# A change to a kernel

A Trainium2 kernel in Tile for eight cores. Each change is traced through the code before it is run; then its result is given, and at the end why.

## The inputs

From the reference program:

~~~python
D_MODEL = 1024
BATCH = 1
SEQ = 1024
DEPTH = 1
CHUNK = 64
Q_BLOCK = 128
A_HEADS = 8
A_HEAD_DIM = 64
A_WIDTH = A_HEADS * A_HEAD_DIM
IDX_HEADS = 4
IDX_DIM = 64
TOPK_MAX = 256
REL_BUCKETS = 32
REL_MAX_DIST = 128
SSM_GROUPS = 16
SSM_GROUP_CH = 16
SSM_WIDTH = SSM_GROUPS * SSM_GROUP_CH
SSM_STATE = 64
DT_MIN = 0.001
DT_MAX = 0.1
MEM_TOKENS = 256
MEM_HEADS = 4
MEM_HEAD_DIM = 64
MEM_WIDTH = MEM_HEADS * MEM_HEAD_DIM
N_BRANCHES = 3
FFN_DIM = 2816
NORM_EPS = 1e-6
IN_SPLITS = (A_WIDTH, A_HEAD_DIM, A_HEAD_DIM, IDX_HEADS * IDX_DIM, IDX_DIM, IDX_HEADS,
             SSM_WIDTH, MEM_WIDTH, N_BRANCHES * D_MODEL)
W_IN_COLS = (A_WIDTH + 2 * A_HEAD_DIM + IDX_HEADS * IDX_DIM + IDX_DIM + IDX_HEADS
             + SSM_WIDTH + MEM_WIDTH + N_BRANCHES * D_MODEL)
kernel_name = 'hybrid_dsa_s5_memory_macaron_block'
~~~

The reference program's inputs, by name, type and shape, before any split over the cores:

~~~text
x: bfloat16 [1, 1024, 1024]
mem: bfloat16 [1, 256, 1024]
ffn1_norm: bfloat16 [1, 1024]
ffn1_w_in: bfloat16 [1, 1024, 5632]
ffn1_w_out: bfloat16 [1, 2816, 1024]
mix_norm: bfloat16 [1, 1024]
w_in: bfloat16 [1, 1024, 4548]
a_q_gain: bfloat16 [1, 64]
a_k_gain: bfloat16 [1, 64]
rel_bias: bfloat16 [32, 8]
w_o_a: bfloat16 [1, 512, 1024]
ssm_lambda_re: bfloat16 [1, 16, 64]
ssm_lambda_im: bfloat16 [1, 16, 64]
ssm_log_dt: bfloat16 [1, 16]
ssm_b_re: bfloat16 [1, 16, 64, 16]
ssm_b_im: bfloat16 [1, 16, 64, 16]
ssm_c_re: bfloat16 [1, 16, 16, 64]
ssm_c_im: bfloat16 [1, 16, 16, 64]
ssm_d: bfloat16 [1, 256]
w_glu: bfloat16 [1, 256, 2048]
mem_norm: bfloat16 [1, 1024]
w_mem_kv: bfloat16 [1, 1024, 512]
m_q_gain: bfloat16 [1, 64]
m_k_gain: bfloat16 [1, 64]
w_o_m: bfloat16 [1, 256, 1024]
w_out: bfloat16 [1, 1024, 1024]
ffn2_norm: bfloat16 [1, 1024]
ffn2_w_in: bfloat16 [1, 1024, 5632]
ffn2_w_out: bfloat16 [1, 2816, 1024]
final_norm: bfloat16 [1, 1024]
~~~

## The kernel

This version passes the check below. Parts that the changes do not touch are left out, as marked.

~~~python
import numpy as np
import ml_dtypes
import concourse.bass as bass
from concourse import mybir
from concourse.libnrt import get_dma_mask_from_physical, logical_to_physical_core_id, PhysicalAddress
F32 = mybir.dt.float32
BF = mybir.dt.bfloat16
F16 = mybir.dt.float16
FR = mybir.dt.float32r
I32 = mybir.dt.int32
A = mybir.AluOpType
AF = mybir.ActivationFunctionType
AX = mybir.AxisListType.X
GROUP = [list(range(8))]
EPS = 1e-6
HID = 1408
NJ = 11
FW = 2176
TWO_PI = 6.283185307179586
NB = 12
def input_shard_spec():
    return {
        "x": (None, ("core_a", "core_b"), None),
        "ffn1_w_out": (None, "hbm", None),
        "ffn2_w_out": (None, "hbm", None),
    }
def _bucket_onehot():
    starts = [0, 1, 2, 3, 4, 5, 6, 7, 8, 12, 16, 23, 32, 46, 64, 91]
    oh = np.zeros((32, FW), np.float32)
    for j in range(2047):
        rel = j - 1023
        b = int(np.searchsorted(starts, abs(rel), side="right")) - 1
        oh[b + (16 if rel > 0 else 0), j] = 1.0
    return oh.astype(ml_dtypes.bfloat16)
def _ssm_mask():
    m = np.zeros((128, 8, 128), np.float32)
    for i in range(8):
        for p in range(128):
            g = (2 * i + (p >= 64)) % 8
            m[p, i, 16 * g:16 * g + 16] = 1.0
    return m.astype(ml_dtypes.bfloat16)
def _core_tables():
    lim = np.zeros((8, 128, 1), np.float32)
    ex = np.zeros((8, 128, 16), np.float32)
    for c in range(8):
        t = 128 * c + 127 - np.arange(128)
        lim[c, :, 0] = (t // 64 + 1) * 64
        for j in range(8):
            if j < c:
                ex[c, :, j] = 128 * (c - 1 - j)
                ex[c, :, 8 + j] = 1.0
    return np.concatenate([lim, ex], axis=2)
def _pair_send(tc, c, dst, src, sem):
    for arm in tc.SwitchCoreId([mybir.EngineType.Pool], n=128):
        tgt = arm.logical - arm.logical % 8 + ((arm.logical % 8) ^ 1)
        tp = logical_to_physical_core_id(tgt, arm.node_id_4)
        pa = PhysicalAddress.from_phys(tp % 128, node_id=arm.node_id_4)
        mask = get_dma_mask_from_physical(int(arm) % 128, tp % 128)
        c.remote_dma(dst, src, remote_sem=sem, pid=pa.pnc, routing_id=pa.rid, dma_engine_mask=mask)
        c.wait_inc(sem, bin(mask).count("1"), acquire=[dst])
def _pair_exchange(tc, dst, src, stream):
    with tc.collective(replica_groups=GROUP, shared_outs=[dst], sems=1, stream=stream) as c:
        _pair_send(tc, c, dst, src, c.sems[0])
def _all_gather(tc, dst, src, stream):
    with tc.collective(replica_groups=GROUP, shared_outs=[dst], sems=1, stream=stream) as c:
        inc = c.remote_dma_broadcast_einops(dst, src, remote_sem=c.sems[0], repeat="R p f -> S p R f")
        c.wait_inc(c.sems[0], inc, acquire=[dst])
def kernel(tc, ins, outs, dbg=None):
    nc = tc.nc
    V, S, P, T, D = nc.vector, nc.scalar, nc.gpsimd, nc.tensor, nc.sync
    pid = nc.partition_id()
    par = pid & 1
    def dump(name, ap):
        if dbg is not None and name in dbg:
            D.dma_start(out=dbg[name][:, :], in_=ap)
    w1 = ins["ffn1_w_in"][0]
    w2 = ins["ffn2_w_in"][0]
    wo1 = ins["ffn1_w_out"][0]
    wo2 = ins["ffn2_w_out"][0]
    win = ins["w_in"][0]
    fscr = nc.dram_tensor("bias_scr", [8, FW], BF, kind="Internal")
    import contextlib
    es = contextlib.ExitStack()
    with es:
# ... lines 85 to 89 left out
        def big(name, dt=F32, n=1024):
            return pa.tile([128, n], dt, name=name, tag="A")
        def bank(name, dt=F32, n=512):
            return pb.tile([128, n], dt, name=name, tag="B")
        def bankc(name, dt=F32, n=512):
            return pc_.tile([128, n], dt, name=name, tag="C")
        def chunk(shape, name):
            return wp.tile(shape, BF, name=name, tag="w")
        def gain_row(name, pool):
            t = pool.tile([128, 1024], BF, name="g_" + name)
            D.dma_start(out=t[:], in_=bass.AP(ins[name], 0, [[0, 128], [1, 1024]]))
            return t
        idf = cp.tile([128, 128], F32, name="idf")
        P.memset(idf[:], 1.0)
        P.affine_select(out=idf[:], in_=idf[:], pattern=[[-1, 128]], compare_op=A.is_equal, fill=0.0,
                        base=0, channel_multiplier=1)
        jf = cp.tile([128, 128], F32, name="jf")
        P.memset(jf[:], 1.0)
        P.affine_select(out=jf[:], in_=jf[:], pattern=[[1, 128]], compare_op=A.is_equal, fill=0.0,
                        base=-127, channel_multiplier=1)
        idh = cp.tile([128, 128], F16, name="idh")
        V.tensor_copy(idh[:], idf[:])
        jh = cp.tile([128, 128], F16, name="jh")
        V.tensor_copy(jh[:], jf[:])
        idb = cp.tile([128, 128], BF, name="idb")
        V.tensor_copy(idb[:], idf[:])
        ones = cp.tile([128, 128], F32, name="ones")
        V.memset(ones[:], 1.0)
        mhalf = cp.tile([128, 16], F32, name="mhalf")
        V.memset(mhalf[:], -0.5)
        def rstd_of(ss, n, k, name):
            v = cp.tile([128, k], F32, name=name + "_v")
            V.tensor_scalar(out=v[:], in0=ss, scalar1=1.0 / n, scalar2=EPS, op0=A.mult, op1=A.add)
            r = cp.tile([128, k], F32, name=name + "_r")
            P.tensor_tensor(out=r[:], in0=v[:], in1=mhalf[:, 0:k], op=A.pow)
            return r
        def rbcast(pool, r, k, name):
            dg = pool.tile([128, k, 128], F32, name=name + "_dg")
            for i in range(k):
                V.tensor_scalar(out=dg[:, i, :], in0=idf[:], scalar1=r[:, i:i + 1], scalar2=None, op0=A.mult)
            ps = bankc(name + "_bp")
            T.matmul(ps[:, 0:k * 128], lhsT=ones[:], rhs=dg[:].rearrange("p a b -> p (a b)"), start=True, stop=True)
            rb = pool.tile([128, k * 128], F32, name=name + "_rb")
            S.copy(rb[:], ps[:, 0:k * 128])
            return rb
        def norm_T(pool, xt, gc, out, name):
            ss = pool.tile([128, 2], F32, name=name + "_ss")
            sq = pool.tile([128, 1024], BF, name=name + "_sq", tag="sq1", bufs=2)
            S.activation(out=sq[:], in_=xt[:, 0, :], func=AF.Square, accum_out=ss[:, 0:1])
            sq = pool.tile([128, 1024], BF, name=name + "_sq", tag="sq1", bufs=2)
            V.scalar_tensor_tensor(out=sq[:], in0=xt[:, 1, :], scalar=1.0, in1=xt[:, 1, :], op0=A.mult,
                                   op1=A.mult, accum_out=ss[:, 1:2])
            r = rstd_of(ss[:], 1024, 2, name)
            tps = []
            for q in range(2):
                tp = bank(name + "_tp", BF, 1024)
                for k in range(4):
                    for a in range(2):
                        o = (k * 2 + a) * 128
                        T.transpose(tp[:, o:o + 128], xt[:, a, (q * 4 + k) * 128:(q * 4 + k) * 128 + 128], idb[:])
                tps.append(tp)
            rb = rbcast(pool, r, 2, name)
            for k in range(8):
                V.scalar_tensor_tensor(out=out[:, k, :], in0=tps[k // 4][:, (k % 4) * 256:(k % 4) * 256 + 256],
                                       scalar=gc[:, k:k + 1], in1=rb[:], op0=A.mult, op1=A.mult)
        def norm_rows(pool, x, gc, out, name):
            ss = pool.tile([128, 1], F32, name=name + "_ss")
            sq = pool.tile([128, 1024], BF, name=name + "_sq", tag="p", bufs=2)
            S.activation(out=sq[:], in_=x[:], func=AF.Square, accum_out=ss[:])
            tps = []
            for q in range(2):
                tp = bank(name + "_tp")
                for k in range(4):
                    T.transpose(tp[:, k * 128:k * 128 + 128], x[:, (q * 4 + k) * 128:(q * 4 + k) * 128 + 128], idf[:])
                tps.append(tp)
            r = rstd_of(ss[:], 1024, 1, name)
            rb = rbcast(pool, r, 1, name)
            for k in range(8):
                V.scalar_tensor_tensor(out=out(k), in0=tps[k // 4][:, (k % 4) * 128:(k % 4) * 128 + 128],
                                       scalar=gc[:, k:k + 1], in1=rb[:], op0=A.mult, op1=A.mult)
        x1 = cp.tile([128, 1024], F32, name="x1")
        def ffn_load(jp, w_in, w_out, tag):
            w = 2 if jp < 5 else 1
            cw = 128 * w
            gch = chunk([128, 8, cw], tag + "g")
            D.dma_start(out=gch[:], in_=w_in[:, bass.ds(par * HID + jp * 256, cw)].rearrange("(k p) c -> p k c", p=128))
            uch = chunk([128, 8, cw], tag + "u")
            D.dma_start(out=uch[:], in_=w_in[:, bass.ds(par * HID + 2816 + jp * 256, cw)].rearrange("(k p) c -> p k c", p=128))
            och = chunk([128, w, 1024], tag + "o")
            D.dma_start(out=och[:], in_=w_out[jp * 256:jp * 256 + cw, :].rearrange("(a p) c -> p a c", p=128))
            return gch, uch, och
        def ffn(h_t, w_in, w_out, exact, fpool, acc_own, acc_oth, tag, chs=()):
            dt = FR if exact else F16
            nconv = [0]
            engs = (V, V, P, V, S, V)
            def weights(ch, n):
                out = []
                h = n // 2
                cf = ch[:].rearrange("p a b -> p (a b)")
                for i in range(2):
                    r = fpool.tile([128, h], FR, name=tag + "wr", tag="wr", bufs=6)
                    e = engs[nconv[0] % 6]
                    nconv[0] += 1
                    (e.copy if e is S else e.tensor_copy)(r[:], cf[:, i * h:i * h + h])
                    out.append(r)
                return out
            for jp in range(6):
                w = 2 if jp < 5 else 1
                cw = 128 * w
                gch, uch, och = chs[jp] if jp < len(chs) else ffn_load(jp, w_in, w_out, tag)
                if exact:
                    gr, ur, orr = weights(gch, 8 * cw), weights(uch, 8 * cw), weights(och, w * 1024)
                    gw = [gr[k // 4][:, (k % 4) * cw:(k % 4) * cw + cw] for k in range(8)]
                    uw = [ur[k // 4][:, (k % 4) * cw:(k % 4) * cw + cw] for k in range(8)]
                    per = 1024 * w // 2
                    ow = lambda a, n: orr[(a * 1024 + n * 512) // per][:, (a * 1024 + n * 512) % per:(a * 1024 + n * 512) % per + 512]
                else:
                    gw = [gch[:, k, :] for k in range(8)]
                    uw = [uch[:, k, :] for k in range(8)]
                    ow = lambda a, n: och[:, a, n * 512:n * 512 + 512]
                for a in range(w):
                    j = jp * 2 + a
                    ps = bank(tag + "ps")
                    for (o, wt) in ((0, gw), (256, uw)):
                        for k in range(8):
                            T.matmul(ps[:, o:o + 256], lhsT=wt[k][:, a * 128:a * 128 + 128], rhs=h_t[k],
                                     start=(k == 0), stop=(k == 7))
                    sl = fpool.tile([128, 256], F32, name=tag + "sl", tag="sl", bufs=3)
                    S.activation(out=sl[:], in_=ps[:, 0:256], func=AF.Silu)
                    hid = fpool.tile([128, 256], dt, name=tag + "hid", tag="hid", bufs=4)
                    V.tensor_tensor(out=hid[:], in0=sl[:], in1=ps[:, 256:512], op=A.mult)
                    for (o, acc) in ((128, acc_oth), (0, acc_own)):
                        for n in range(2):
                            T.matmul(acc[:, n * 512:n * 512 + 512], lhsT=hid[:, o:o + 128],
                                     rhs=ow(a, n), start=(j == 0), stop=(j == NJ - 1))
        pre = es.enter_context(tc.sbuf_pool(name="pre", bufs=1))
        with tc.sbuf_pool(name="f1", bufs=1) as fp:
            xb = fp.tile([128, 2, 1024], BF, name="xb")
            D.dma_start(out=xb[:, 0, :], in_=ins["x"][0, bass.ds(par * 128, 128), :])
            D.dma_start(out=xb[:, 1, :], in_=ins["x"][0, bass.ds((1 - par) * 128, 128), :])
            graw = fp.tile([32, 128], BF, name="graw")
            for i, n in enumerate(("ffn1_norm", "mix_norm", "mem_norm", "ffn2_norm")):
                D.dma_start(out=graw[i * 8:i * 8 + 8, :], in_=ins[n][0].rearrange("(k p) -> k p", p=128))
            gps = bankc("gps", BF, 32)
            T.transpose(gps[:], graw[:], idb[0:32, 0:32])
            gcol = pre.tile([128, 32], F32, name="gcol")
            V.tensor_copy(gcol[:], gps[:])
            hT = fp.tile([128, 8, 256], FR, name="hT1")
            norm_T(fp, xb, gcol[:, 0:8], hT, "n1")
            acc_own = big("acc_own")
            acc_oth = big("acc_oth")
            ffn([hT[:, k, :] for k in range(8)], w1, wo1, True, fp, acc_own, acc_oth, "f1")
            K = _prep_small(tc, ins, pre, fp, bankc, pid, idf, fscr)
            _prep_big(tc, ins, K, pre, fp, bankc, chunk, norm_T, rstd_of, idf, idh, gcol)
            po = fp.tile([128, 1024], F32, name="po1")
            pr = fp.tile([128, 1024], F32, name="pr1")
            V.tensor_copy(po[:, 0:512], acc_oth[:, 0:512])
            S.copy(po[:, 512:1024], acc_oth[:, 512:1024])
            _pair_exchange(tc, pr[:], po[:], "xa")
            x1a = fp.tile([128, 1024], F32, name="x1a", tag="x1a", bufs=1)
            V.scalar_tensor_tensor(out=x1a[:], in0=acc_own[:], scalar=0.5, in1=xb[:, 0, :], op0=A.mult, op1=A.add)
            V.scalar_tensor_tensor(out=x1[:], in0=pr[:], scalar=0.5, in1=x1a[:], op0=A.mult, op1=A.add)
        dump("x1", x1[:])
        x2 = cp.tile([128, 1024], F32, name="x2")
        with tc.sbuf_pool(name="mid", bufs=1, reuse_waits="tile") as mp:
            _middle(tc, ins, dump, cp, mp, wp, big, bank, bankc, norm_rows, gcol, chunk, gain_row, rstd_of, x1, x2, pid,
                    idf, jf, idh, jh, idb, win, fscr, K)
        dump("x2", x2[:])
        with tc.sbuf_pool(name="f2", bufs=1, reuse_waits="tile") as fp:
            gf = gain_row("final_norm", fp)
            h2 = fp.tile([128, 2, 8, 128], F16, name="h2T")
            chs = [ffn_load(jp, w2, wo2, "f2") for jp in range(3)]
            norm_rows(fp, x2, gcol[:, 24:32], lambda k: h2[:, 0, k, :], "n2")
            hs = fp.tile([128, 1024], F16, name="h2s")
            for q in range(2):
                P.tensor_copy(hs[:, q * 512:q * 512 + 512], h2[:, 0, q * 4:q * 4 + 4, :].rearrange("p k c -> p (k c)"))
            hr = fp.tile([128, 1024], F16, name="h2r")
            _pair_exchange(tc, hr[:], hs[:], "xb")
            V.tensor_copy(h2[:, 1], hr[:].rearrange("p (k c) -> p k c", k=8))
            acc_own = big("acc_own2")
            acc_oth = big("acc_oth2")
            ffn([h2[:, :, k, :] for k in range(8)], w2, wo2, False, fp, acc_own, acc_oth, "f2", chs)
            po = fp.tile([128, 1024], F32, name="po2")
            pr = fp.tile([128, 1024], F32, name="pr2")
            V.tensor_copy(po[:, 0:512], acc_oth[:, 0:512])
            S.copy(po[:, 512:1024], acc_oth[:, 512:1024])
            _pair_exchange(tc, pr[:], po[:], "xc")
            x3a = fp.tile([128, 1024], F32, name="x3a")
            V.scalar_tensor_tensor(out=x3a[:], in0=acc_own[:], scalar=0.5, in1=x2[:], op0=A.mult, op1=A.add)
            x3 = fp.tile([128, 1024], F32, name="x3")
            V.scalar_tensor_tensor(out=x3[:], in0=pr[:], scalar=0.5, in1=x3a[:], op0=A.mult, op1=A.add)
            ss3 = fp.tile([128, 1], F32, name="ss3")
            sq3 = fp.tile([128, 1024], BF, name="sq3")
            S.activation(out=sq3[:], in_=x3[:], func=AF.Square, accum_out=ss3[:])
            r3 = rstd_of(ss3[:], 1024, 1, "r3")
            ob = fp.tile([128, 1024], BF, name="ob")
            V.scalar_tensor_tensor(out=ob[:], in0=x3[:], scalar=r3[:, 0:1], in1=gf[:], op0=A.mult, op1=A.mult)
            every = fp.tile([128, 8, 1024], BF, name="every")
            _all_gather(tc, every[:], ob[:], "og")
            for r in range(8):
                D.dma_start(out=outs[0][0, r * 128:r * 128 + 128, :], in_=every[:, r, :])
def _prep_small(tc, ins, pre, tmp, bank, pid, idf, fscr):
    nc = tc.nc
    V, S, P, T = nc.vector, nc.scalar, nc.gpsimd, nc.tensor
    D = nc.sync
    t = lambda shape, dt, name, **kw: pre.tile(shape, dt, name=name, **kw)
    u = lambda shape, dt, name, **kw: tmp.tile(shape, dt, name=name, **kw)
    ohn = nc.inline_tensor(_bucket_onehot(), name="bucket_onehot")
    ctab = nc.inline_tensor(_core_tables(), name="core_tables")
    smk = nc.inline_tensor(_ssm_mask(), name="ssm_mask")
    tab = t([128, 17], F32, "tab")
    D.dma_start(out=tab[:], in_=ctab[bass.ds(pid, 1), :, :].rearrange("a p f -> (a p) f"))
    def col64(name, sc=None):
        c = t([128, 1], BF, "c_" + name)
        src = ins[name]
        D.dma_start(out=c[0:64, :], in_=bass.AP(src, 0, [[1, 64], [1, 1]]))
        D.dma_start(out=c[64:128, :], in_=bass.AP(src, 0, [[1, 64], [1, 1]]))
        f = t([128, 1], F32, "cf_" + name)
        V.tensor_scalar(out=f[:], in0=c[:], scalar1=(sc or 1.0), scalar2=None, op0=A.mult)
        return f
    gq, gk = col64("a_q_gain"), col64("a_k_gain", 0.125)
    gmq, gmk = col64("m_q_gain"), col64("m_k_gain", 0.125)
    rb = t([32, 8], BF, "rb")
    D.dma_start(out=rb[:], in_=ins["rel_bias"][:, :])
    ohs = u([32, FW], BF, "ohs", tag="oh")
    D.dma_start(out=ohs[:], in_=ohn[:, :])
    fs = u([8, FW], BF, "fs", tag="ohf")
    for c in range(0, FW, 512):
        n = min(512, FW - c)
        bp = bank("bp")
        T.matmul(bp[0:8, 0:n], lhsT=rb[:], rhs=ohs[:, c:c + n], start=True, stop=True)
        V.tensor_copy(fs[:, c:c + n], bp[0:8, 0:n])
    nc.sync.dma_start(out=fscr[:, :], in_=fs[:])
    prm = t([8, 3, 128], F32, "prm")
    praw = t([8, 3, 128], BF, "praw")
    D.dma_start(out=praw[:, 0, :], in_=ins["ssm_lambda_re"][0].flatten().rearrange("(i q) -> i q", i=8))
    D.dma_start(out=praw[:, 1, :], in_=ins["ssm_lambda_im"][0].flatten().rearrange("(i q) -> i q", i=8))
    pld = t([8, 2], BF, "pld")
    D.dma_start(out=pld[:], in_=ins["ssm_log_dt"][0].rearrange("(i q) -> i q", i=8))
    V.tensor_copy(praw[:, 2, :].rearrange("p (a b) -> p a b", a=2), pld[:].unsqueeze(2).to_broadcast([8, 2, 64]))
    V.tensor_copy(prm[:], praw[:])
    pp = bank("pp")
    for i in range(3):
        T.transpose(pp[:, i * 8:i * 8 + 8], prm[:, i, :], idf[0:8, 0:8])
    pc = t([128, 3, 8], F32, "pc")
    V.tensor_copy(pc[:].rearrange("p a b -> p (a b)"), pp[:, 0:24])
# ... lines 336 to 338 left out
    S.activation(out=dt_[:], in_=pc[:, 2, :], func=AF.Exp)
    adt, th = sm("adt"), sm("th")
    V.tensor_tensor(out=adt[:], in0=lr, in1=dt_[:], op=A.mult)
    V.scalar_tensor_tensor(out=th[:], in0=li, scalar=1.0 / TWO_PI, in1=dt_[:], op0=A.mult, op1=A.mult)
    def frac(eng, out, in_, tmpi, tmpf, shift):
        if shift:
            eng.tensor_scalar(out=out, in0=in_, scalar1=shift, scalar2=None, op0=A.add)
            in_ = out
        eng.tensor_copy(tmpi, in_)
        eng.tensor_copy(tmpf, tmpi)
        eng.tensor_tensor(out=out, in0=in_, in1=tmpf, op=A.subtract)
    n1 = t([128, 128], F32, "n1")
    P.iota(n1[:], pattern=[[1, 128]], base=1, channel_multiplier=0, allow_small_or_imprecise_dtypes=True)
    RP = [u([128, 512], F32, f"RP{i}") for i in range(2)]
    for i in range(2):
        y2 = u([128, 512], F32, "y2", tag="tA", bufs=3)
        P.tensor_tensor(out=y2[:].rearrange("p (k c) -> p k c", k=4), in0=adt[:, 4 * i:4 * i + 4].unsqueeze(2).to_broadcast([128, 4, 128]),
                        in1=n1[:].unsqueeze(1).to_broadcast([128, 4, 128]), op=A.mult)
        S.activation(out=RP[i][:], in_=y2[:], func=AF.Exp)
    ti8 = t([128, 8], I32, "ti8")
    tf8 = sm("tf8")
    f0, f1 = sm("f0"), sm("f1")
    frac(V, f0[:], th[:], ti8[:], tf8[:], 0)
    frac(V, f1[:], f0[:], ti8[:], tf8[:], 0.25)
    mag, sn, cs = sm("mag"), sm("sn"), sm("cs")
    S.activation(out=mag[:], in_=adt[:], func=AF.Exp)
    S.activation(out=sn[:], in_=f0[:], func=AF.Sin, scale=6.283185)
    S.activation(out=cs[:], in_=f1[:], func=AF.Sin, scale=6.283185)
    ar, ai = sm("ar"), sm("ai")
    V.tensor_tensor(out=ar[:], in0=mag[:], in1=cs[:], op=A.mult)
    V.tensor_tensor(out=ai[:], in0=mag[:], in1=sn[:], op=A.mult)
    den, d2, fr, fi, am = sm("den"), sm("d2"), sm("fr"), sm("fi"), sm("am")
    V.tensor_tensor(out=den[:], in0=lr, in1=lr, op=A.mult)
    V.tensor_tensor(out=d2[:], in0=li, in1=li, op=A.mult)
    V.tensor_tensor(out=den[:], in0=den[:], in1=d2[:], op=A.add)
    V.reciprocal(out=den[:], in_=den[:])
    V.tensor_scalar(out=am[:], in0=ar[:], scalar1=-1.0, scalar2=None, op0=A.add)
    V.tensor_tensor(out=fr[:], in0=am[:], in1=lr, op=A.mult)
    V.tensor_tensor(out=d2[:], in0=ai[:], in1=li, op=A.mult)
    V.tensor_tensor(out=fr[:], in0=fr[:], in1=d2[:], op=A.add)
    V.tensor_tensor(out=fr[:], in0=fr[:], in1=den[:], op=A.mult)
    V.tensor_tensor(out=fi[:], in0=ai[:], in1=lr, op=A.mult)
    V.tensor_tensor(out=d2[:], in0=am[:], in1=li, op=A.mult)
    V.tensor_tensor(out=fi[:], in0=fi[:], in1=d2[:], op=A.subtract)
    V.tensor_tensor(out=fi[:], in0=fi[:], in1=den[:], op=A.mult)
    k64 = lambda name: t([128, 8, 8], F32, name)
    ca, cf, cs_, sn_, ci = k64("ca"), k64("cf"), k64("ccs"), k64("csn"), t([128, 8, 8], I32, "ci")
    nj = tab[:, 1:9].unsqueeze(1).to_broadcast([128, 8, 8])
    mj = tab[:, 9:17].unsqueeze(1).to_broadcast([128, 8, 8])
    e8 = lambda ap: ap.unsqueeze(2).to_broadcast([128, 8, 8])
    V.tensor_tensor(out=ca[:], in0=e8(adt[:]), in1=nj, op=A.mult)
    cw = k64("cw")
    S.activation(out=cw[:], in_=ca[:], func=AF.Exp)
    V.tensor_tensor(out=cw[:], in0=cw[:], in1=mj, op=A.mult)
    V.tensor_tensor(out=ca[:], in0=e8(f0[:]), in1=nj, op=A.mult)
    frac(V, ca[:], ca[:], ci[:], cf[:], 0)
    S.activation(out=sn_[:], in_=ca[:], func=AF.Sin, scale=6.283185)
    frac(V, ca[:], ca[:], ci[:], cf[:], 0.25)
    S.activation(out=cs_[:], in_=ca[:], func=AF.Sin, scale=6.283185)
    WR, WI = k64("WR"), k64("WI")
    V.tensor_tensor(out=WR[:], in0=cw[:], in1=cs_[:], op=A.mult)
    V.tensor_tensor(out=WI[:], in0=cw[:], in1=sn_[:], op=A.mult)
    return dict(tab=tab, gq=gq, gk=gk, gmq=gmq, gmk=gmk, f0=f0, fr=fr, fi=fi, mag=mag, n1=n1, RP=RP, WR=WR, WI=WI, frac=frac, smk=smk)
def _prep_big(tc, ins, K, pre, tmp, bank, chunk, norm_T, rstd_of, idf, idh, gcol):
    nc = tc.nc
    V, S, P, T, D = nc.vector, nc.scalar, nc.gpsimd, nc.tensor, nc.sync
    t = lambda shape, dt, name, **kw: pre.tile(shape, dt, name=name, **kw)
    u = lambda shape, dt, name, **kw: tmp.tile(shape, dt, name=name, **kw)
    v3 = lambda ap, k=8: ap.rearrange("p (k c) -> p k c", k=k)
    tA = lambda: u([128, 512], F32, "tA", tag="tA", bufs=3)
    f0, fr, fi, frac, gmk, smk = K["f0"], K["fr"], K["fi"], K["frac"], K["gmk"], K["smk"]
    COS, SIN = t([128, 1024], F32, "COS"), t([128, 1024], F32, "SIN")
    RCr, RSr = t([128, 1024], FR, "RCr"), t([128, 1024], FR, "RSr")
    nb = K["n1"][:].unsqueeze(1).to_broadcast([128, 4, 128])
    for i in range(2):
        sl = slice(i * 512, i * 512 + 512)
        y0 = tA()
        tI = u([128, 512], I32, "tI", tag="tI", bufs=2)
        P.tensor_tensor(out=v3(y0[:], 4), in0=f0[:, 4 * i:4 * i + 4].unsqueeze(2).to_broadcast([128, 4, 128]), in1=nb, op=A.mult)
        V.tensor_copy(tI[:], y0[:])
        P.tensor_tensor(out=y0[:], in0=y0[:], in1=tI[:], op=A.subtract)
        S.activation(out=SIN[:, sl], in_=y0[:], func=AF.Sin, scale=6.283185)
        y1 = tA()
        V.tensor_scalar(out=tI[:], in0=y0[:], scalar1=0.25, scalar2=None, op0=A.add)
        V.scalar_tensor_tensor(out=y1[:], in0=y0[:], scalar=0.25, in1=tI[:], op0=A.add, op1=A.subtract)
        S.activation(out=COS[:, sl], in_=y1[:], func=AF.Sin, scale=6.283185)
        P.tensor_tensor(out=RCr[:, sl], in0=K["RP"][i][:], in1=COS[:, sl], op=A.mult)
        P.tensor_tensor(out=RSr[:, sl], in0=K["RP"][i][:], in1=SIN[:, sl], op=A.mult)
    bc_raw = u([128, 2, 8, 16], BF, "b_raw")
    for q, nm in enumerate(("ssm_b_re", "ssm_b_im")):
        D.dma_start(out=bc_raw[:, q], in_=ins[nm][0].rearrange("g p c -> (g p) c").rearrange("(i q) c -> q i c", q=128))
    mk = u([128, 8, 128], BF, "mk")
    D.dma_start(out=mk[:], in_=smk[:, :, :])
    h16 = lambda ap: ap.unsqueeze(2).to_broadcast([128, 8, 16])
    bbr, bbi, bt = u([128, 8, 16], F32, "bbr"), u([128, 8, 16], F32, "bbi"), u([128, 8, 16], F32, "bt")
    V.tensor_tensor(out=bbr[:], in0=bc_raw[:, 0], in1=h16(fr[:]), op=A.mult)
    V.tensor_tensor(out=bt[:], in0=bc_raw[:, 1], in1=h16(fi[:]), op=A.mult)
    V.tensor_tensor(out=bbr[:], in0=bbr[:], in1=bt[:], op=A.subtract)
    V.tensor_tensor(out=bbi[:], in0=bc_raw[:, 1], in1=h16(fr[:]), op=A.mult)
    V.tensor_tensor(out=bt[:], in0=bc_raw[:, 0], in1=h16(fi[:]), op=A.mult)
    V.tensor_tensor(out=bbi[:], in0=bbi[:], in1=bt[:], op=A.add)
    BT = []
    for nm, bb in (("BTr", bbr), ("BTi", bbi)):
        o = t([128, 8, 128], FR, nm)
        for hf in range(2):
            bpad = tA()
            P.tensor_tensor(out=bpad[:].rearrange("p (i a c) -> p i a c", i=4, a=8),
                            in0=mk[:, hf * 4:hf * 4 + 4].rearrange("p i (a c) -> p i a c", a=8),
                            in1=bb[:, hf * 4:hf * 4 + 4].unsqueeze(2).to_broadcast([128, 4, 8, 16]), op=A.mult)
            bps = bank("bps")
            for i in range(4):
                T.transpose(bps[:, i * 128:i * 128 + 128], bpad[:, i * 128:i * 128 + 128], idf[:])
            S.copy(o[:, hf * 4:hf * 4 + 4, :], bps[:].rearrange("p (k c) -> p k c", k=4))
        BT.append(o)
    CC = []
    for nm in ("ssm_c_re", "ssm_c_im"):
        craw = u([128, 2, 64], BF, "craw_" + nm)
        D.dma_start(out=craw[:], in_=ins[nm][0].rearrange("g c p -> (g c) p").rearrange("(i q) p -> q i p", q=128))
        cdup = u([128, 2, 2, 64], F32, "cd_" + nm)
        V.tensor_copy(cdup[:], craw[:].unsqueeze(2).to_broadcast([128, 2, 2, 64]))
        cps = bank("cps")
        for i in range(2):
            T.transpose(cps[:, i * 128:i * 128 + 128], cdup[:, i].rearrange("p a b -> p (a b)"), idf[:])
        cc = t([128, 8, 32], F32, "cc_" + nm)
        V.memset(cc[:], 0.0)
        src = cps[:, 0:256].rearrange("p (i a c) -> p i a c", i=8, a=2)
        V.tensor_copy(cc[0:64, :, 0:16], src[0:64, :, 0, :])
        V.tensor_copy(cc[64:128, :, 16:32], src[64:128, :, 1, :])
        CC.append(cc)
    Cr, Ci = CC
    CrR, CiN = t([128, 8, 32], FR, "CrR"), t([128, 8, 32], FR, "CiN")
    V.tensor_copy(CrR[:], Cr[:])
    V.tensor_scalar(out=CiN[:], in0=Ci[:], scalar1=-1.0, scalar2=None, op0=A.mult)
    dbc = t([128, 256], BF, "dbc")
    D.dma_start(out=dbc[:], in_=bass.AP(ins["ssm_d"], 0, [[0, 128], [1, 256]]))
    mx = u([128, 2, 1024], BF, "memx")
    D.dma_start(out=mx[:], in_=ins["mem"][0].rearrange("(a p) d -> p a d", p=128))
    mw = []
    for hf in range(2):
        c = chunk([128, 4, 512], "mkv")
        D.dma_start(out=c[:], in_=ins["w_mem_kv"][0][hf * 512:hf * 512 + 512, :].rearrange("(k p) c -> p k c", p=128))
        mw.append(c)
    hmT = u([128, 8, 256], F16, "hmT")
    norm_T(tmp, mx, gcol[:, 16:24], hmT, "nm")
    mkT = t([128, 2, 256], F16, "mkT")
    mv = t([128, 2, 256], F16, "mv")
    for a in range(2):
        kvp = bank("kvp")
        for k in range(8):
            T.matmul(kvp[:], lhsT=hmT[:, k, a * 128:a * 128 + 128], rhs=mw[k // 4][:, k % 4, :], start=(k == 0), stop=(k == 7))
        S.copy(mv[:, a, :], kvp[:, 256:512])
        sq = u([128, 256], F32, "mksq", tag="mksq", bufs=2)
        S.activation(out=sq[:], in_=kvp[:, 0:256], func=AF.Square)
        ks = u([128, 4], F32, "mks", tag="mks", bufs=2)
        V.tensor_reduce(out=ks[:], in_=v3(sq[:], 4), axis=AX, op=A.add)
        kr = rstd_of(ks[:], 64, 4, f"mkr{a}")
        kn = u([128, 256], F16, "mkn", tag="mkn", bufs=2)
        V.tensor_tensor(out=v3(kn[:], 4), in0=v3(kvp[:, 0:256], 4), in1=kr[:].unsqueeze(2).to_broadcast([128, 4, 64]), op=A.mult)
        tk = bank("tkm", F16, 256)
        for i in range(2):
            T.transpose(tk[:, i * 128:i * 128 + 128], kn[:, i * 128:i * 128 + 128], idh[:])
        V.tensor_scalar(out=mkT[:, :, a * 128:a * 128 + 128], in0=v3(tk[:], 2), scalar1=gmk[:], scalar2=None, op0=A.mult)
    K.update(COS=COS, SIN=SIN, RCr=RCr, RSr=RSr, BT=BT, Cr=Cr, Ci=Ci, CrR=CrR, CiN=CiN, dbc=dbc, mkT=mkT, mv=mv)
def _middle(tc, ins, dump, cp, mp, wp, big, bank, bankc, norm_rows, gcol, chunk, gain_row, rstd_of, x1, x2, pid,
            idf, jf, idh, jh, idb, win, fscr, K):
    nc = tc.nc
    V, S, P, T, D = nc.vector, nc.scalar, nc.gpsimd, nc.tensor, nc.sync
    def t(shape, dt, name, **kw):
        return mp.tile(shape, dt, name=name, **kw)
    def W8(name, **kw):
        return mp.tile([128, 1024], F32, name=name, **kw)
    v3 = lambda ap, k=8: ap.rearrange("p (k c) -> p k c", k=k)
    def wcols(c0, n, name):
        a = chunk([128, 4, n], name)
        D.dma_start(out=a[:], in_=win[0:512, c0:c0 + n].rearrange("(k p) c -> p k c", p=128))
        b = chunk([128, 4, n], name)
        D.dma_start(out=b[:], in_=win[512:1024, c0:c0 + n].rearrange("(k p) c -> p k c", p=128))
        return lambda k, lo=0, hi=n: (a if k < 4 else b)[:, k % 4, lo:hi]
    tab, gq, gk, gmq, gmk, mag = K["tab"], K["gq"], K["gk"], K["gmq"], K["gmk"], K["mag"]
    COS, SIN, RCr, RSr, BT, Cr, Ci, CrR, CiN, dbc, mkT, mv, WR, WI = (K[n] for n in (
# ... lines 519 to 521 left out
    io = W8("io", tag="W", bufs=3)
    P.iota(io[:], pattern=[[1, 1024]], base=0, channel_multiplier=0, allow_small_or_imprecise_dtypes=True)
    score, cmask = W8("score"), t([128, 1024], BF, "cmask", tag="cm")
    one = t([128, 1], BF, "one")
# ... lines 526 to 528 left out
    V.tensor_scalar(out=cmask[:], in0=io[:], scalar1=tab[:, 0:1], scalar2=-1e30, op0=A.is_ge, op1=A.mult)
    h32 = W8("h32", tag="W", bufs=3)
    norm_rows(mp, x1, gcol[:, 8:16], lambda k: h32[:, k * 128:k * 128 + 128], "nx")
    hhi, hlo = t([128, 8, 128], F16, "hhi"), t([128, 8, 128], F16, "hlo")
    for q in range(2):
        S.copy(hhi[:, q * 4:q * 4 + 4, :], v3(h32[:, q * 512:q * 512 + 512], 4))
        V.tensor_tensor(out=hlo[:, q * 4:q * 4 + 4, :], in0=v3(h32[:, q * 512:q * 512 + 512], 4), in1=hhi[:, q * 4:q * 4 + 4, :], op=A.subtract)
# ... lines 536 to 546 left out
    V.tensor_copy(wif[:], p1[:, 448:452])
    tki = bank("tki")
    T.transpose(tki[0:64, 0:128], kif[:], idf[:])
    kk = t([128, 128], F16, "kk")
    V.tensor_copy(kk[0:64, :], tki[0:64, 0:128])
    V.tensor_tensor(out=kk[64:128, :], in0=tki[0:64, 0:128], in1=kk[0:64, :], op=A.subtract)
    KI = t([128, 8, 128], F16, "KI")
    _all_gather(tc, KI[:], kk[:], "gk")
    tqi = bank("tqi")
    for h in range(4):
        T.transpose(tqi[:, h * 128:h * 128 + 128], qid[:, h].rearrange("p a d -> p (a d)"), jf[:])
    qhi, qlo = t([128, 512], F16, "qhi"), t([128, 512], F16, "qlo")
    S.copy(qhi[:], tqi[:])
    V.tensor_tensor(out=qlo[0:64, :], in0=tqi[0:64, :], in1=qhi[0:64, :], op=A.subtract)
    twi = bankc("twi")
    T.matmul(twi[:, 0:4], lhsT=jf[:], rhs=wif[:], start=True, stop=True)
    wab, wsg = t([128, 4], F32, "wab"), t([128, 4], F32, "wsg")
    S.activation(out=wab[:], in_=twi[:, 0:4], func=AF.Abs, scale=1.0 / 16)
    S.activation(out=wsg[:], in_=twi[:, 0:4], func=AF.Sign)
    wQ = wcols(0, 512, "wQ")
    p2 = bank("p2")
    for k in range(8):
        T.matmul(p2[:], lhsT=hhi[:, k, :], rhs=wQ(k), start=(k == 0), stop=(k == 7))
    wU = wcols(964, 512, "wU")
    p3 = bankc("p3")
    for k in range(8):
        T.matmul(p3[:], lhsT=hhi[:, k, :], rhs=wU(k), start=(k == 0), stop=(k == 7))
# ... lines 574 to 576 left out
    S.activation(out=sq13[:, 512:576], in_=p1[:, 0:64], func=AF.Square)
    S.activation(out=sq13[:, 0:512], in_=p2[:], func=AF.Square)
    S.activation(out=sq13[:, 576:832], in_=p3[:, 256:512], func=AF.Square)
    s13 = t([128, 13], F32, "s13")
    V.tensor_reduce(out=s13[:], in_=v3(sq13[:], 13), axis=AX, op=A.add)
    r13 = rstd_of(s13[:], 64, 13, "r13")
    kn = t([128, 2, 64], F16, "kn")
    V.tensor_scalar(out=kn[:], in0=p1[:, 0:64].unsqueeze(1).to_broadcast([128, 2, 64]), scalar1=r13[:, 8:9], scalar2=None, op0=A.mult)
    tkk = bank("tkk", F16, 128)
    T.transpose(tkk[:], kn[:].rearrange("p a d -> p (a d)"), idh[:])
    V.tensor_scalar(out=kv[:, 0:128], in0=tkk[:], scalar1=gk[:], scalar2=None, op0=A.mult)
    KV = t([128, 8, 192], F16, "KV")
    _all_gather(tc, KV[:], kv[:], "gv")
    qn = t([128, 512], F16, "qn")
    V.tensor_tensor(out=v3(qn[:]), in0=v3(p2[:]), in1=r13[:, 0:8].unsqueeze(2).to_broadcast([128, 8, 64]), op=A.mult)
    tq = bank("tq", F16, 512)
    for i in range(4):
        T.transpose(tq[:, i * 128:i * 128 + 128], qn[:, i * 128:i * 128 + 128], jh[:])
    qT = t([128, 4, 128], F16, "qT")
    V.tensor_scalar(out=qT[:], in0=v3(tq[:], 4), scalar1=gq[:], scalar2=None, op0=A.mult)
    qmn = t([128, 256], F16, "qmn")
    V.tensor_tensor(out=v3(qmn[:], 4), in0=v3(p3[:, 256:512], 4), in1=r13[:, 9:13].unsqueeze(2).to_broadcast([128, 4, 64]), op=A.mult)
    tqm = bank("tqm", F16, 256)
    for i in range(2):
        T.transpose(tqm[:, i * 128:i * 128 + 128], qmn[:, i * 128:i * 128 + 128], idh[:])
    qmT = t([128, 2, 128], F16, "qmT")
    V.tensor_scalar(out=qmT[:], in0=v3(tqm[:], 2), scalar1=gmq[:], scalar2=None, op0=A.mult)
    un = t([128, 256], F32, "un")
    S.copy(un[:], p3[:, 0:256])
    for h in range(4):
        sp = big("sp")
        for n in range(2):
            o = sp[:, n * 512:n * 512 + 512]
            rhs = KI[:, n * 4:n * 4 + 4, :]
            T.matmul(o, lhsT=qhi[:, h * 128:h * 128 + 128], rhs=rhs, start=True, stop=False)
            T.matmul(o, lhsT=qlo[0:64, h * 128:h * 128 + 128], rhs=rhs[0:64], start=False, stop=True)
        rel = W8("rel", tag="W", bufs=3)
        S.activation(out=rel[:], in_=sp[:], func=AF.Relu, scale=wab[:, h:h + 1])
        if h == 0:
            V.tensor_scalar(out=score[:], in0=rel[:], scalar1=wsg[:, 0:1], scalar2=None, op0=A.mult)
        else:
            V.scalar_tensor_tensor(out=score[:], in0=rel[:], scalar=wsg[:, h:h + 1], in1=score[:], op0=A.mult, op1=A.add)
    mx1, mn1 = t([128, 1], F32, "mx1"), t([128, 1], F32, "mn1")
    V.tensor_reduce(out=mn1[:], in_=score[:], axis=AX, op=A.min)
    V.tensor_tensor_reduce(out=score[:], in0=score[:], in1=cmask[:], op0=A.add, op1=A.max, scale=1.0, scalar=-3e38, accum_out=mx1[:])
    dump("score", score[:])
    wid, mid = t([128, 1], F32, "wid"), t([128, 1], F32, "mid")
    V.tensor_tensor(out=wid[:], in0=mx1[:], in1=mn1[:], op=A.subtract)
    V.scalar_tensor_tensor(out=mid[:], in0=wid[:], scalar=0.5, in1=mn1[:], op0=A.mult, op1=A.add)
    NS = 544
# ... lines 627 to 629 left out
    for i in range(NB + 1):
        V.tensor_scalar(out=stp[:, i:i + 1], in0=wid[:], scalar1=0.5 ** (i + 1), scalar2=None, op0=A.mult)
    for i in range(NB):
        cA, cD = t([128, 1], F32, "cA", tag="cA", bufs=2), t([128, 1], F32, "cD", tag="cD", bufs=2)
        S.activation(out=cmpa[:], in_=score[:, NS:1024], func=AF.Sign, scale=-1.0, bias=mid[:], accum_out=cA[:])
        V.tensor_scalar(out=cmpo[:], in0=score[:, 0:NS], scalar1=mid[:], scalar2=None, op0=A.is_ge, op1=A.add, accum_out=cD[:])
        ml = t([128, 1], F32, "ml", tag="ml", bufs=2)
        V.tensor_tensor(out=ml[:], in0=mid[:], in1=stp[:, i + 1:i + 2], op=A.subtract)
        c = t([128, 1], F32, "cc", tag="cc", bufs=2)
        V.scalar_tensor_tensor(out=c[:], in0=cA[:], scalar=-0.5, in1=cD[:], op0=A.mult, op1=A.add)
        g = t([128, 1], F32, "gg", tag="gg", bufs=2)
        V.tensor_scalar(out=g[:], in0=c[:], scalar1=256.0 - (1024 - NS) / 2, scalar2=stp[:, i:i + 1], op0=A.is_ge, op1=A.mult)
        m2 = t([128, 1], F32, "m2", tag="m2", bufs=2)
        V.tensor_tensor(out=m2[:], in0=g[:], in1=ml[:], op=A.add)
        mid = m2
    hi = t([128, 1], F32, "hi")
    V.scalar_tensor_tensor(out=hi[:], in0=stp[:, NB:NB + 1], scalar=1.0625, in1=mid[:], op0=A.mult, op1=A.add)
    cg = t([128, 1], F32, "cg")
    gt = t([128, 1024], BF, "gt")
    V.tensor_scalar(out=gt[:], in0=score[:], scalar1=hi[:], scalar2=None, op0=A.is_gt, op1=A.add, accum_out=cg[:])
    low = t([128, 1024], F32, "low", tag="W", bufs=3)
    V.scalar_tensor_tensor(out=low[:], in0=gt[:], scalar=-2e30, in1=score[:], op0=A.mult, op1=A.add)
    m8 = t([128, 8], F32, "m8")
    V.max(out=m8[:], in_=low[:])
    ix = t([128, 1], F32, "ix")
    V.tensor_scalar(out=ix[:], in0=cg[:], scalar1=-1.0, scalar2=255.0, op0=A.mult, op1=A.add)
    V.tensor_scalar(out=ix[:], in0=ix[:], scalar1=7.0, scalar2=0.0, op0=A.min, op1=A.max)
    m8x = t([128, 8], F32, "m8x")
    tau = t([128, 1], F32, "tau")
    V.scalar_tensor_tensor(out=m8x[:], in0=i8[:], scalar=ix[:], in1=m8[:], op0=A.is_equal, op1=A.mult, accum_out=tau[:])
    V.tensor_scalar(out=tau[:], in0=tau[:], scalar1=-5e29, scalar2=None, op0=A.max)
    n2, m8g = t([128, 1], F32, "n2"), t([128, 8], F32, "m8g")
    V.tensor_scalar(out=m8g[:], in0=m8[:], scalar1=tau[:], scalar2=None, op0=A.is_gt, op1=A.add, accum_out=n2[:])
    V.tensor_tensor(out=n2[:], in0=n2[:], in1=cg[:], op=A.add)
    V.tensor_scalar(out=n2[:], in0=n2[:], scalar1=-1.0, scalar2=256.0, op0=A.mult, op1=A.add)
    eq = t([128, 1024], BF, "eq", tag="Bh", bufs=4)
    V.tensor_scalar(out=eq[:], in0=score[:], scalar1=tau[:], scalar2=None, op0=A.is_equal)
    cum = t([128, 1024], F32, "cum", tag="W", bufs=3)
    V.tensor_tensor_scan(out=cum[:], data0=one[:].to_broadcast([128, 1024]), data1=eq[:], initial=0.0, op0=A.mult, op1=A.add)
    V.scalar_tensor_tensor(out=eq[:], in0=cum[:], scalar=n2[:], in1=eq[:], op0=A.is_gt, op1=A.mult)
    V.scalar_tensor_tensor(out=gt[:], in0=score[:], scalar=tau[:], in1=eq[:], op0=A.is_lt, op1=A.add)
    dump("sel", gt[:])
    M = t([128, 1024], BF, "M", tag="cm")
    V.tensor_scalar(out=M[:], in0=gt[:], scalar1=-30000.0, scalar2=None, op0=A.mult)
    oacc = bank("oacc")
    rs = t([128, 8], F32, "rs")
    for h in range(8):
        lg = big("lg")
        b0 = 64 * (h % 2)
        Bh = t([128, 1024], BF, "Bh", tag="Bh", bufs=4)
        D.dma_start(out=Bh[:], in_=bass.AP(fscr, (7 - pid) * 128 + h * FW, [[1, 128], [1, 1024]]))
        for n in range(2):
            o = lg[:, n * 512:n * 512 + 512]
            T.matmul(o, lhsT=qT[b0:b0 + 64, h // 2, :], rhs=KV[b0:b0 + 64, n * 4:n * 4 + 4, 0:128], start=True, stop=False)
            T.matmul(o, lhsT=idb[:], rhs=Bh[:, n * 512:n * 512 + 512], start=False, stop=True)
        nm = t([128, 1], F32, "nm", tag="nm", bufs=3)
        lm_ = W8("lmk", tag="W", bufs=3)
        V.tensor_tensor_reduce(out=lm_[:], in0=lg[:], in1=M[:], op0=A.add, op1=A.max, scale=1.0, scalar=-3e38, accum_out=nm[:])
        nn = t([128, 1], F32, "nn", tag="nn", bufs=3)
        V.tensor_scalar(out=nn[:], in0=nm[:], scalar1=-1.0, scalar2=None, op0=A.mult)
        p = t([128, 1024], F16, "p", tag="p", bufs=2)
        S.activation(out=p[:], in_=lm_[:], func=AF.Exp, bias=nn[:], accum_out=rs[:, h:h + 1])
# ... lines 692 to 699 left out
    V.reciprocal(out=ri[:], in_=rs[:])
    on = t([128, 512], F16, "on")
    V.tensor_tensor(out=v3(on[:]), in0=v3(oacc[:]), in1=ri[:].unsqueeze(2).to_broadcast([128, 8, 64]), op=A.mult)
    to = bank("to", F16, 512)
# ... lines 704 to 710 left out
        ps = bankc("pg")
# ... lines 712 to 715 left out
        S.activation(out=gts[:, n * 512:n * 512 + 512], in_=ps[:], func=AF.Tanh, scale=0.5)
# ... lines 717 to 753 left out
    E = t([128, 2, 8], F32, "E")
    e1 = sm("e1")
    P.tensor_tensor(out=E[:, 0], in0=c_e, in1=zr_e, op=A.mult)
    P.tensor_tensor(out=e1[:], in0=s_e, in1=zi_e, op=A.mult)
    P.tensor_tensor(out=E[:, 0], in0=E[:, 0], in1=e1[:], op=A.subtract)
    P.tensor_tensor(out=E[:, 1], in0=s_e, in1=zr_e, op=A.mult)
    P.tensor_tensor(out=e1[:], in0=c_e, in1=zi_e, op=A.mult)
    P.tensor_tensor(out=E[:, 1], in0=E[:, 1], in1=e1[:], op=A.add)
    EA = t([128, 8, 16], F32, "EA")
# ... lines 763 to 767 left out
    V.tensor_tensor(out=c1[:], in0=WR[:], in1=er, op=A.mult)
    V.tensor_tensor(out=c2[:], in0=WI[:], in1=ei, op=A.mult)
    V.tensor_tensor(out=c1[:], in0=c1[:], in1=c2[:], op=A.subtract)
    V.tensor_reduce(out=s0[:, 0], in_=c1[:], axis=AX, op=A.add)
    V.tensor_tensor(out=c1[:], in0=WR[:], in1=ei, op=A.mult)
    V.tensor_tensor(out=c2[:], in0=WI[:], in1=er, op=A.mult)
    V.tensor_tensor(out=c1[:], in0=c1[:], in1=c2[:], op=A.add)
    V.tensor_reduce(out=s0[:, 1], in_=c1[:], axis=AX, op=A.add)
# ... lines 776 to 778 left out
    P.tensor_tensor(out=g1[:], in0=Cr[:], in1=h32(s0[:, 0]), op=A.mult)
    P.tensor_tensor(out=g2[:], in0=Ci[:], in1=h32(s0[:, 1]), op=A.mult)
    P.tensor_tensor(out=G1[:], in0=g1[:], in1=g2[:], op=A.subtract)
    g3, g4 = t([128, 8, 32], F32, "g3"), t([128, 8, 32], F32, "g4")
    P.tensor_tensor(out=g3[:], in0=Cr[:], in1=h32(s0[:, 1]), op=A.mult)
    P.tensor_tensor(out=g4[:], in0=Ci[:], in1=h32(s0[:, 0]), op=A.mult)
    P.tensor_tensor(out=g3[:], in0=g3[:], in1=g4[:], op=A.add)
    P.tensor_scalar(out=G2[:], in0=g3[:], scalar1=-1.0, scalar2=None, op0=A.mult)
# ... lines 787 to 792 left out
    P.tensor_tensor(out=yd[:], in0=un[:], in1=dbc[:], op=A.mult)
    y = t([128, 256], F32, "y")
    V.tensor_tensor(out=y[:], in0=yd[:], in1=yp[:, 0:256], op=A.add)
# ... lines 796 to 898 left out
~~~

## The check

Each version is built for the chip and then run in the instruction-level simulator with its race detector on. The run must end, and the outputs must be finite and agree with the reference within bounds. A version can fail by a data race, a semaphore race, a deadlock, NaN or inf, wrong values, a read of memory that it has not written, or a refusal by the build. The simulator fills memory that was never written with NaN and refuses most reads of bytes that still belong to an earlier tile. Tile gives a tile its slot at its first write; tiles of one tag take their slots in the order in which the code first writes them, while other ready work may be reordered; a deadlock over slots is found when the kernel is built.

## Change 1, to the kernel above

~~~diff
--- before.py
+++ after.py
@@ -132,7 +132,7 @@
             rb = pool.tile([128, k * 128], F32, name=name + "_rb")
             S.copy(rb[:], ps[:, 0:k * 128])
             return rb
-        def norm_T(pool, xt, gc, out, name):
+        def norm_T(pool, xt, gc, out, name, bank=bank):
             ss = pool.tile([128, 2], F32, name=name + "_ss")
             sq = pool.tile([128, 1024], BF, name=name + "_sq", tag="sq1", bufs=2)
             S.activation(out=sq[:], in_=xt[:, 0, :], func=AF.Square, accum_out=ss[:, 0:1])
@@ -178,7 +178,7 @@
             och = chunk([128, w, 1024], tag + "o")
             D.dma_start(out=och[:], in_=w_out[jp * 256:jp * 256 + cw, :].rearrange("(a p) c -> p a c", p=128))
             return gch, uch, och
-        def ffn(h_t, w_in, w_out, exact, fpool, acc_own, acc_oth, tag, chs=()):
+        def ffn(h_t, w_in, w_out, exact, fpool, acc_own, acc_oth, tag, chs=(), side=None):
             dt = FR if exact else F16
             nconv = [0]
             engs = (V, V, P, V, S, V)
@@ -222,6 +222,8 @@
                         for n in range(2):
                             T.matmul(acc[:, n * 512:n * 512 + 512], lhsT=hid[:, o:o + 128],
                                      rhs=ow(a, n), start=(j == 0), stop=(j == NJ - 1))
+                if side is not None:
+                    side(jp)
         pre = es.enter_context(tc.sbuf_pool(name="pre", bufs=1))
         with tc.sbuf_pool(name="f1", bufs=1) as fp:
             xb = fp.tile([128, 2, 1024], BF, name="xb")
@@ -238,9 +240,13 @@
             norm_T(fp, xb, gcol[:, 0:8], hT, "n1")
             acc_own = big("acc_own")
             acc_oth = big("acc_oth")
-            ffn([hT[:, k, :] for k in range(8)], w1, wo1, True, fp, acc_own, acc_oth, "f1")
-            K = _prep_small(tc, ins, pre, fp, bankc, pid, idf, fscr)
-            _prep_big(tc, ins, K, pre, fp, bankc, chunk, norm_T, rstd_of, idf, idh, gcol)
+            K = {}
+            def side(jp):
+                if jp == 0:
+                    K.update(_prep_small(tc, ins, pre, fp, bankc, pid, idf, fscr))
+                if jp == 1:
+                    _prep_big(tc, ins, K, pre, fp, bankc, chunk, norm_T, rstd_of, idf, idh, gcol)
+            ffn([hT[:, k, :] for k in range(8)], w1, wo1, True, fp, acc_own, acc_oth, "f1", side=side)
             po = fp.tile([128, 1024], F32, name="po1")
             pr = fp.tile([128, 1024], F32, name="pr1")
             V.tensor_copy(po[:, 0:512], acc_oth[:, 0:512])
@@ -479,7 +485,7 @@
         D.dma_start(out=c[:], in_=ins["w_mem_kv"][0][hf * 512:hf * 512 + 512, :].rearrange("(k p) c -> p k c", p=128))
         mw.append(c)
     hmT = u([128, 8, 256], F16, "hmT")
-    norm_T(tmp, mx, gcol[:, 16:24], hmT, "nm")
+    norm_T(tmp, mx, gcol[:, 16:24], hmT, "nm", bank)
     mkT = t([128, 2, 256], F16, "mkT")
     mv = t([128, 2, 256], F16, "mv")
     for a in range(2):
~~~

### Trace

1. The hunks in order.
 - Hunk 1: `norm_T` gains a parameter `bank=bank`, so the two PSUM tiles named `name + "_tp"` can come from a tag other than "B".
 - Hunk 2: `ffn` gains `side=None`.
 - Hunk 3: at the end of each of the six `jp` trips `ffn` calls `side(jp)`.
 - Hunk 4: `_prep_small` and `_prep_big` move from after the first `ffn` into its trips 0 and 1. `K` becomes a dict filled by `K.update`. This touches the tags "w", "C", "tA", "tI" and the pools `pre` and `f1`.
 - Hunk 5: the call in `_prep_big` passes its own `bank` as the last argument of `norm_T`. This touches tag "C".

2. Python binding of hunk 1. Does `bank=bank` resolve when the `def` runs? `def bank(name, dt=F32, n=512)` stands earlier in the same function, so the default is the tag "B" helper. The first call, `norm_T(fp, xb, gcol[:, 0:8], hT, "n1")`, leaves it at the default, so its two `n1_tp` tiles are in "B" and `n1_bp` is in "C", as before.

3. Hunks 2 and 3. `if side is not None:` sits outside `for a in range(w)`, so it is called with jp = 0, 1, ..., 5, once per trip. The second `ffn`, "f2", passes no `side`. In trips 2 to 5 `side` does nothing. No index of the matmuls changes: `start=(j == 0)` is at j = 0 only and `stop` at j = 10.

4. Does anything placed between the accumulating matmuls disturb `acc_own` and `acc_oth`? The prep's matmuls and transposes with `start=True` clear bits in their own bank only: the Trainium skill's PSUM page gives the zero region as one 2 KiB bank times the written quadrants. `acc_own` and `acc_oth` are live tiles of tag "A" and each holds two whole banks; tags "B" and "C" are other banks. The open groups keep their bits.

5. The names read by the moved code. `_prep_small` needs `pre`, `fp`, `bankc`, `pid`, `idf`, `fscr`, all created before the `ffn` call. `_prep_big` needs `gcol`, written by `V.tensor_copy(gcol[:], gps[:])` before `ffn`, and `K["f0"]`, `K["fr"]`, `K["RP"]` and others, which come from the returned dict. Trip 0 runs `K.update(_prep_small(...))` before trip 1 reads them. `_prep_big` ends in `K.update(COS=COS, ...)` on the same dict object, and `_middle` gets that dict. No name is missing. A few lines of `_prep_small` are left out; they are not altered.

6. Tag "w". In trip 1 the first writes are the `gch`, `uch`, `och` loads, then the two `mkv` chunks, then trip 2's loads. The number of slots is in left-out lines. `mkv` is read by the `kvp` matmuls, which need `hmT` from `norm_T(..., "nm", bank)`. Trip 2's chunks may therefore wait on `kvp`, and `kvp` must not wait on them. `kvp` depends on nothing from trip 2 on, so by itself this is only an order; whether `hmT` can be produced is a separate question.

7. Which tag does `bank` mean inside `_prep_big`? The signature is `_prep_big(tc, ins, K, pre, tmp, bank, chunk, norm_T, ...)` and the call passes `bankc` in that place. So `norm_T(tmp, mx, gcol[:, 16:24], hmT, "nm", bank)` takes its `_tp` tiles from `pc_.tile(..., tag="C")`.

8. Count of live "C" tiles in that call, by hand.
 - q = 0: `tp = bank("nm_tp", BF, 1024)`, 1024 × 2 = 2048 bytes, one whole bank of "C". Eight `T.transpose` calls write it.
 - q = 1: a second such tile, another bank of "C".
 - Then `rb = rbcast(pool, r, 2, name)`. `rbcast` was not altered: `ps = bankc(name + "_bp")`, a third "C" tile of 512 × 4 = 2048 bytes, first written by `T.matmul(ps[:, 0:k * 128], lhsT=ones[:], ...)` and read by `S.copy(rb[:], ps[:, 0:k * 128])`.
 - Only afterwards do the eight `V.scalar_tensor_tensor` instructions read `tps[k // 4]`, each with `in1=rb[:]`: k = 0 to 3 read the first tile, k = 4 to 7 the second.
 So all three are live at once, where earlier it was two of "B" and one of "C".

9. How many slots can "C" have? The pool lines are left out, but the printed uses bound them. PSUM has 8 banks per partition. Tag "A" tiles are `[128, 1024]` F32, 4096 bytes, two banks. `acc_own` and `acc_oth` are both live through all of `ffn`, accumulating together, so "A" has at least two slots: 4 banks. Tag "B" likely has at least two slots, since the default `norm_T` and `norm_rows` write two `_tp` tiles before `rbcast` and read them after it, and `before.py` passes with those. That is likely 2 more banks. What is left for "C" is then at most 8 − 4 − 2 = 2 banks, so likely at most two slots. The three pools have helpers used throughout, within the same kernel scope.

10. Can two slots serve the three tiles? Tiles of one tag take their slots in the order of their first writes: `nm_tp` 0, `nm_tp` 1, `nm_bp`. With two slots, `nm_bp` needs the slot of `nm_tp` 0 or of `nm_tp` 1, each released after its last reader, the `V.scalar_tensor_tensor` with k = 3 or with k = 7. Both readers need `rb`. `rb` is written by `S.copy` from `nm_bp`. `nm_bp` cannot be written until one of the two slots is free. The circle is closed:
 `nm_bp` matmul → release of `nm_tp` 0 or 1 → scalar_tensor_tensor k = 0..3 or 4..7 → `rb` → `S.copy` → `nm_bp` matmul.
 With one slot it is met sooner: `nm_tp` 1 waits for `nm_tp` 0, whose readers need `rb`. Could reordering of other ready work help? No: the cycle consists of data dependencies and slot order only, and no other work frees those tiles.

11. Remaining places, briefly. The "tA" tag has three buffers in both prep functions, and both users are moved together with the same order between them. `sq1` has two buffers, and its tiles are only scratch outputs. The new "C" operands are legal: a BF transpose of BF `mx` with `idb` into a BF tile, and only one PSUM input for the Vector instruction, with `rb` and `gc` in SBUF. Nothing there precedes the cycle, and SBUF allocations are the same tiles as before.

12. Weighing. The interleaving itself (steps 3 to 6) shows no fault. The change of tag for the `nm_tp` tiles makes three simultaneously live tiles in a tag that likely has at most two slots, on every schedule. It should be found while the kernel is built, as a deadlock over slots. The only uncertainty is the left-out pool lines, and the bank count of step 9 likely bounds them. The forecast is a deadlock.

Verdict before the run: it deadlocks (chance of passing: 4 in 100).

### Result

The version deadlocked.

~~~text
concourse.bass_interp.DeadlockException: Deadlock detected!
Tile nm_bp_608 (needed by I-609, InstMatmult from kernel.py::131) is waiting for a slot of tag 'C' of pool 'pc' (bufs=2); all of that tag's slots are held by nm_tp_587, nm_tp_596.
Tile wG_1903 (needed by I-1904, InstDMACopy from kernel.py::521) is waiting for a slot of tag 'w' of pool 'wring' (bufs=11); all of that tag's slots are held by mkv_573, mkv_575, wA_1236, wA_1238, wG_1863, wG_1865, wG_1901, wQ_1289, wQ_1291, wU_1302, wU_1304.
If the tiles on a line above must be live at the same time, raise bufs= for their tag or give some of them another tag.
Core 0, ins I-611, InstTensorCopy from kernel.py::133 deadlocked waiting for instruction I-609, InstMatmult from kernel.py::131 to complete in instruction I-611
Core 0, ins I-612, InstTensorScalarPtr from kernel.py::153 deadlocked waiting for instruction I-611, InstTensorCopy from kernel.py::133 to complete in instruction I-612
Core 0, ins I-613, InstTensorScalarPtr from kernel.py::153 deadlocked waiting for instruction I-611, InstTensorCopy from kernel.py::133 to complete in instruction I-613
Core 0, ins I-613, InstTensorScalarPtr from kernel.py::153 deadlocked waiting for instruction I-612, InstTensorScalarPtr from kernel.py::153 to start in instruction I-613
Core 0, ins I-614, InstTensorScalarPtr from kernel.py::153 deadlocked waiting for instruction I-612, InstTensorScalarPtr from kernel.py::153 to start in instruction I-614
Core 0, ins I-615, InstTensorScalarPtr from concourse/kernels/
~~~

## Trying a fix

Step 10 found this circle: the matmul I-609 into nm_bp_608 waits for tag 'C' (bufs=2), held by nm_tp_587 and nm_tp_596, whose readers, I-612 onward, need I-611's copy. Calling rbcast before the transposes cures it with the tiles still in "C". The wG_1903 line likely only follows, through mkv.

~~~diff
--- before.py
+++ after.py
@@ -141,4 +141,5 @@
                                    op1=A.mult, accum_out=ss[:, 1:2])
             r = rstd_of(ss[:], 1024, 2, name)
+            rb = rbcast(pool, r, 2, name)
             tps = []
             for q in range(2):
@@ -149,5 +150,4 @@
                         T.transpose(tp[:, o:o + 128], xt[:, a, (q * 4 + k) * 128:(q * 4 + k) * 128 + 128], idb[:])
                 tps.append(tp)
-            rb = rbcast(pool, r, 2, name)
             for k in range(8):
                 V.scalar_tensor_tensor(out=out[:, k, :], in0=tps[k // 4][:, (k % 4) * 256:(k % 4) * 256 + 256],
~~~

nm_bp now takes a "C" slot first and frees it after S.copy, which needs no nm_tp tile. The two nm_tp tiles then fit in two slots, and kvp and tkm follow as they were. No tile is added, and every value stays the same. The risk is a second fault of the interleaving that this deadlock hid, in tag "w" or in left-out lines; the printed dependencies show none, so a pass is likely. Chance of passing: 89 in 100.

The patched version was refused by the build.

~~~text
(TensorTensor: I-475)Source Kernel "test_kernel:timed_kernel"File "kernel.py",line 425 [INTERNAL_ERROR] [NCC_IBIR766] Instruction I-475 (TensorTensor) cannot run on engine Pool: the Pool engine does not support a mixed int/float TensorTensor (in0=float32, in1=int32). This is an instruction-specific engine requirement. Please check if the opcode is allowed to run on this engine with this exact instruction configuration. - Please open a support ticket at https:/issues/new. You may also be able to obtain more information using the 'XLA_IR_DEBUG' and 'XLA_HLO_DEBUG' environment variables.
~~~

### A second try, on top of the first

The first fault is gone: no slot deadlock is reported, and another fault that it hid now shows. The build refuses I-475 at kernel.py line 425, a TensorTensor on Pool with in0=float32 and in1=int32. Counting down from the left-out lines gives P.tensor_tensor(out=y0[:], in0=y0[:], in1=tI[:], op=A.subtract) in _prep_big, where y0 is F32 and tI is I32. The change moved the call of _prep_big but did not alter this line, and the message does not show why it is refused only now. The repair has to take the mixed pair off Pool. The y1 line already gives the Vector engine an F32 in0 and this I32 in1 in a scalar_tensor_tensor, so that form is used, with a multiply by 1.0. The other printed Pool tensor_tensor lines show only float operands.

~~~diff
--- before.py
+++ after.py
@@ -423,5 +423,5 @@
         P.tensor_tensor(out=v3(y0[:], 4), in0=f0[:, 4 * i:4 * i + 4].unsqueeze(2).to_broadcast([128, 4, 128]), in1=nb, op=A.mult)
         V.tensor_copy(tI[:], y0[:])
-        P.tensor_tensor(out=y0[:], in0=y0[:], in1=tI[:], op=A.subtract)
+        V.scalar_tensor_tensor(out=y0[:], in0=y0[:], scalar=1.0, in1=tI[:], op0=A.mult, op1=A.subtract)
         S.activation(out=SIN[:, sl], in_=y0[:], func=AF.Sin, scale=6.283185)
         y1 = tA()
~~~

The Vector engine subtracts the same operands, and the multiply by 1.0 changes no value; the rounded integers are small, so their conversion to fp32 is exact. Both inputs start at partition 0 and no tile is added. The order of y0's writer and readers stays. What may remain is a refusal or a race further on that the build had not reached, and the message names one instruction only. A pass is likely. Chance of passing: 86 in 100.

The patched version passed the check.

The run confirms both patches together, with the `side` calls and the `nm_tp` tiles in "C" kept; the patched version was not run on a chip. The circle is cured. In "C" the second `nm_tp` now waits for `S.copy`, and the subtraction leaves Pool for the Vector engine. "The other printed Pool tensor_tensor lines show only float operands" goes too far: `c_e`, `s_e`, `zr_e`, `zi_e` and `s0`, among others, come from left-out lines.

## Why change 1 failed

A tile takes its slot at its first write and frees it after its last reader, so a tile on which the last readers of other tiles of its tag depend must get its slot before those tiles hold every slot; the check text gives the slot rule. In the first kernel the `nm_tp` tiles were in "B", and of the three `nm_bp` alone drew from "C".

The second rule is the build's, as the message puts it for this subtract: the Pool engine does not support a mixed int/float TensorTensor (in0=float32, in1=int32). The line that breaks it stands unaltered in the first kernel, which passes, and nothing printed shows what let it through there.

The deadlock stops the build while the instructions are being ordered, so no program exists and nothing reaches a chip.

The trace in hindsight. Steps 8 to 10 decided the deadlock, and they hold. Step 9 had to bound "C" because the pool lines are left out, and the message confirms its bound. Step 6 left open whether `hmT` can be produced; the circle shows that it cannot. The finding of step 12 that the interleaving "shows no fault" is borne out as to slots and order: the patched version keeps the `side` calls and passes. The trace did not look at the operand types of the moved Pool instructions, one of which the build refused once the circle was gone.

To carry over. When a change moves a helper's PSUM tiles to another tag, count every tile of that tag live at once, including those that an inner helper such as `rbcast` draws from it before the earlier tiles' last readers can run; where the inner tile needs none of the others, drawing it first can open the circle.
